# A change to a kernel

A Trainium2 kernel in raw Bass. Each change is traced through the code before it is run; then its result is given, and at the end why.

## The inputs

From the reference program:

~~~python
D_MODEL = 1024
BATCH = 1
SEQ = 1024
DEPTH = 1
CHUNK = 64
D_MIX = D_MODEL
A_WIDTH = 512
A_GROUPS = 4
A_GROUP_DIM = A_WIDTH // A_GROUPS
A_BLOCK = 128
B_HEADS = 8
B_HEAD_DIM = 64
B_WIDTH = B_HEADS * B_HEAD_DIM
B_KV_DIM = B_HEAD_DIM
IDX_HEADS = 8
IDX_DIM = 64
TOPK_MAX = 256
Q_BLOCK = 128
NORM_EPS = 1e-6
NEG = -1e30
IN_SIZES = (A_WIDTH, A_WIDTH, A_WIDTH,
            B_WIDTH, B_KV_DIM, B_KV_DIM, B_WIDTH,
            IDX_HEADS * IDX_DIM, IDX_DIM, IDX_HEADS)
D_IN = 3272
kernel_name = "hybrid_sgu_dsa_chunk_causal_block"
_drawn_inputs = setup_inputs
def setup_inputs(seed: int = 0) -> dict:
    key = jax.random.key(seed)
    ks = jax.random.split(key, 11)
    f32 = jnp.float32
    return {
        "x": jax.random.normal(ks[0], (BATCH, SEQ, D_MODEL), f32),
        "norm_gain": 1.0 + 0.02 * jax.random.normal(ks[1], (DEPTH, D_MODEL), f32),
        "w_in": jax.random.normal(ks[2], (DEPTH, D_MODEL, D_IN), f32) * D_MODEL ** -0.5,
        "sgu_norm_gain": 1.0 + 0.02 * jax.random.normal(ks[3], (DEPTH, A_WIDTH), f32),
        "sgu_w": jax.random.normal(ks[4], (DEPTH, A_GROUPS, A_BLOCK, A_BLOCK), f32) * A_BLOCK ** -0.5,
        "sgu_b": 1.0 + 0.1 * jax.random.normal(ks[5], (DEPTH, A_GROUPS, A_BLOCK), f32),
        "q_norm_gain": 1.0 + 0.02 * jax.random.normal(ks[6], (DEPTH, B_HEAD_DIM), f32),
        "k_norm_gain": 1.0 + 0.02 * jax.random.normal(ks[7], (DEPTH, B_HEAD_DIM), f32),
        "idx_k_norm_gain": 1.0 + 0.02 * jax.random.normal(ks[8], (DEPTH, IDX_DIM), f32),
        "branch_norm_gain": 1.0 + 0.02 * jax.random.normal(ks[9], (DEPTH, D_MIX), f32),
        "w_out": jax.random.normal(ks[10], (DEPTH, D_MIX, D_MODEL), f32) * D_MIX ** -0.5,
    }
def setup_inputs(seed=0):
    import zlib
    import numpy as np
    out = dict(_drawn_inputs(seed))
    spreads = {}
    factors = {'sgu_norm_gain': 8.0,
     'sgu_b': 2.994,
     'q_norm_gain': 8.0,
     'k_norm_gain': 8.0,
     'branch_norm_gain': 5.554}
    for name, (base, spread) in spreads.items():
        noise = np.random.default_rng([zlib.crc32(name.encode()), seed]).standard_normal(out[name].shape)
        drawn = base * np.exp(spread * noise) if base else spread * noise
        out[name] = __import__('jax').numpy.asarray(drawn.astype(out[name].dtype))
    for name, factor in factors.items():
        out[name] = (out[name] * factor).astype(out[name].dtype)
    return out
~~~

## The kernel

This version passes the check below. Parts that the changes do not touch are left out, as marked.

~~~python
from contextlib import ExitStack
import concourse.bass as bass
from concourse import mybir
F32 = mybir.dt.float32
F32R = mybir.dt.float32r
F16 = mybir.dt.float16
BF16 = mybir.dt.bfloat16
I32 = mybir.dt.int32
I8 = mybir.dt.int8
ALU = mybir.AluOpType
ACT = mybir.ActivationFunctionType
AX = mybir.AxisListType
P = 128
HALF = 64
BANK = 512
TOPK = 256
# ... lines 17 to 19 left out
def hybrid_block(nc, x, norm_gain, w_in, sgu_norm_gain, sgu_w, sgu_b, q_norm_gain, k_norm_gain,
                 idx_k_norm_gain, branch_norm_gain, w_out, out):
    _, S, D = x.shape
    T = S // P
# ... lines 24 to 26 left out
    DH = q_norm_gain.shape[1]
# ... lines 28 to 40 left out
    KVI, IQ, BQ, AV, AU, AZ, BZ, O1, O2 = range(9)
    chunk_src = {IQ: o_iq, AV: o_av, AU: o_au, AZ: o_az, BZ: o_bz, BQ: o_bq}
    def unit(c, t):
        return t if c == KVI else T * c + t - T0
    UNITS = unit(BZ, T - 1) + 1
    def keys(t):
        return P * (t + 1)
    ROUNDS_FROM = 2
    SPLIT = 5
# ... lines 50 to 52 left out
    with ctx:
        def psum(name, shape):
            return ctx.enter_context(nc.psum_tensor(name, shape, F32))
        def sem(name):
            return ctx.enter_context(nc.semaphore(name))
# ... lines 58 to 60 left out
        def place(name, shape, dt, at=None):
            n = size_of[dt]
            for s in shape[1:]:
                n *= s
            where = top[0] if at is None else at
            if at is None:
                top[0] = where + (n + 31) // 32 * 32
                assert top[0] <= nc.sbuf_usable_end, (name, top[0] - nc.sbuf_usable_end)
            return nc.alloc_sbuf_tensor_at(name, shape, dt, offset=where)
# ... lines 70 to 85 left out
        FREE = 4
# ... lines 87 to 120 left out
        nat = place("nat", [P, 2, BANK], F32)
# ... lines 122 to 128 left out
        yT = place("yT", [P, 4, P], F32, at=top[0])
        wT_sgu = place("wT_sgu", [P, G, P], F32)
        q_in = [place("q_in0", [P, B_W], F32, at=zone_k), place("q_in1", [P, B_W], F32, at=top[0])]
        vg_row = place("vg_row", [P, A_W], F32)
        gt = place("gt", [P, S], I8)
        eq = place("eq", [P, S], I8)
        x_sq = place("x_sq", [P, S], BF16, at=top[0])
        rank = place("rank", [P, S], F16)
        g_in = place("g_in", [P, KB], F32)
        g_out = place("g_out", [P, KB], F32)
        gq = place("gq", [P, 1], F32)
        gk = place("gk", [P, 1], F32)
        gik = place("gik", [P, 1], F32)
        bias_s = place("bias_s", [P, G], F32)
        q_scale = place("q_scale", [P, H], F32)
# ... lines 144 to 149 stand in the diff
        bn6 = place("bn6", [P, G, 6], F32)
        vstat = place("vstat", [P, G, 2], F32)
        vrstd = place("vrstd", [P, G], F32)
        ya_ms = place("ya_ms", [P, T, G], F32)
        ya_r = place("ya_r", [P, T, G], F32)
        cnt = place("cnt", [P, T], F32)
        sign_sum = place("sign_sum", [P, T - SPLIT], F32)
        succ = place("succ", [P, T], I32)
        delta = place("delta", [P, T], I32)
        cand = place("cand", [P, T], I32)
        room = place("room", [P, T], F32)
        qss = place("qss", [P, H], F32)
        qr = place("qr", [P, H], F32)
        negmax = place("negmax", [P, 2, H], F32)
        den = place("den", [P, 2, H], F32)
# ... lines 165 to 170 left out
        ps_proj = [psum(f"ps_proj{i}", [P, BANK]) for i in range(2)]
        ps_tp = [psum(f"ps_tp{i}", [P, BANK]) for i in range(2)]
        ps_lg = [psum(f"ps_lg{i}", [P, S]) for i in range(2)]
        ps_out, ps_pv = ps_proj
# ... lines 175 to 182 left out
        consts_loaded = sem("consts_loaded")
        sgu_loaded = sem("sgu_loaded")
        last_w_loaded = [sem(f"last_w_loaded{i}") for i in range(2)]
        setup_step = sem("setup_step")
        ident_ready = sem("ident_ready")
        dist_ready = sem("dist_ready")
        w_scaled = sem("w_scaled")
        w_hi_done = sem("w_hi_done")
        w_lo_done = sem("w_lo_done")
        xT_done = sem("xT_done")
        ss_done = sem("ss_done")
        ms_ready = sem("ms_ready")
        rstd_ready = sem("rstd_ready")
        x_hi_done = sem("x_hi_done")
# ... lines 197 to 202 stand in the diff
        khat_done = sem("khat_done")
        kvi_used = sem("kvi_used")
        kT_done = sem("kT_done")
        k_hi_done = sem("k_hi_done")
        k_lo_done = sem("k_lo_done")
        sguT_done = sem("sguT_done")
        sguT_copied = sem("sguT_copied")
        qiT_done = sem("qiT_done")
        qi_hi_done = sem("qi_hi_done")
        qi_lo_done = sem("qi_lo_done")
        logits_done = sem("logits_done")
        relu_done = sem("relu_done")
        score_acc = sem("score_acc")
        vstat_done = sem("vstat_done")
# ... lines 217 to 228 left out
        z_stored = [sem(f"z_stored{i}") for i in range(2)]
# ... lines 230 to 248 left out
        succ_wanted = sem("succ_wanted")
# ... lines 250 to 296 left out
        assert sum(STEPS_BZ) == KB * (T - FREE)
        last_units = {}
        for m in range(len(STEPS_BZ)):
            for n in range(sum(STEPS_BZ[:m]), sum(STEPS_BZ[:m + 1])):
                if n % KB == KB - 1:
                    last_units[m] = FREE + n // KB
# ... lines 303 to 332 left out
        def _(sp):
# ... lines 334 to 338 left out
            def load_w(c, k):
# ... lines 340 to 343 left out
                if c < O1:
                    src = w_in[0, P * k:P * (k + 1), chunk_src[c]:chunk_src[c] + BANK]
                else:
                    src = w_out[0, P * k:P * (k + 1), BANK * (c - O1):BANK * (c - O1 + 1)]
                sp.dma_start(stage[:, n % NSTAGE, :], src).then_inc(stage_loaded[n % NSTAGE], 16)
            def rows(t):
                return slice(P * t, P * (t + 1))
            def load_q(t):
                if t >= 2:
                    sp.wait_ge(qT_done, t - 1)
                sp.dma_start(q_in[t % 2][:, :], q_dram[rows(t), :]).then_inc(q_loaded[t % 2], 16)
# ... lines 355 to 383 left out
            def store_z(t):
                sp.wait_ge(proj_evac, unit(BZ, t) + 1)
                sp.dma_start(z_dram[P * t:P * (t + 1), :],
                             nat[:, unit(BZ, t) % 2, :]).then_inc(z_stored[t % 2], 16)
            def store_q(t):
                sp.wait_ge(q_normed, t + 1)
                sp.dma_start(q_dram[P * t:P * (t + 1), :],
                             nat[:, unit(BQ, t) % 2, :]).then_inc(q_stored[t % 2], 16)
# ... lines 392 to 398 left out
            for c in (AU, AZ, BZ):
# ... lines 400 to 407 left out
            def load_z(t):
                if t >= 2:
                    sp.wait_ge(y_gated, t - 1)
                sp.dma_start(z_in[t % 2], z_dram[rows(t), :].rearrange("p (k c) -> p k c", c=P)
                             ).then_inc(z_loaded[t % 2], 16)
            for t in range(T):
                if t == 0:
                    for k in range(NSTAGE):
                        load_w(O1, k)
                elif t + NSTAGE - 1 < KB:
                    load_w(O1, t + NSTAGE - 1)
# ... lines 419 to 426 left out
            def load_res(t):
# ... lines 428 to 431 left out
                sp.dma_start(res[t], x[0, rows(t), :].rearrange("p (k c) -> p k c", c=P)
                             ).then_inc(*res_signal(t))
            def store_out(t):
                sp.wait_ge(out_ready, 2 * (t + 1))
                sp.dma_start(out[0, rows(t), :].rearrange("p (k c) -> p k c", c=P),
                             res[t]).then_inc(out_stored, 16)
            sp.wait_ge(proj_done, UNITS)
# ... lines 439 to 442 left out
            for i in range(2):
                sp.wait_ge(z_stored[i], 16 * T // 2)
# ... lines 445 to 455 left out
            for n in range(2):
                sp.wait_ge(out_ready, 2 * T - 1 + n)
                sp.dma_start(out[0, rows(T - 1), BANK * n:BANK * (n + 1)].rearrange("p (k c) -> p k c", c=P),
# ... lines 459 to 461 left out
        def _(pool):
# ... lines 463 to 467 left out
            pool.tensor_tensor(fold[:, :], ident[:, 0:DH], ident[:, DH:P], ALU.add).then_inc(fold_ready, 1)
# ... lines 469 to 482 left out
            def scale_w(n):
# ... lines 484 to 494 left out
                if n == KB * O1:
                    pool.wait_ge(consts_loaded, CONSTS)
                gain = g_in if n < KB * O1 else g_out
                pool.tensor_scalar(raw, raw, gain[:, k:k + 1], 1.0, ALU.mult, ALU.mult).then_inc(w_scaled, 1)
# ... lines 499 to 502 left out
            def rstd_rows(t):
                pool.wait_ge(ss_done, t + 1)
                pool.tensor_scalar(rstd_x[:, t:t + 1], ss_x[:, t:t + 1], 1.0 / D, EPS, ALU.mult,
                                   ALU.add).then_inc(ms_ready, 1)
                pool.wait_ge(ms_ready, t + 1)
                pool.tensor_tensor(rstd_x[:, t:t + 1], rstd_x[:, t:t + 1], nhalf[:, 0:1],
                                   ALU.pow).then_inc(rstd_ready, 1)
            def k_rows(t):
                rows = kvi[:, t % 2, :]
                pool.wait_ge(proj_evac, unit(KVI, t) + 1)
                pool.tensor_copy(v_hl[:, t, 0:DH], rows[:, DH:NKV]).then_inc(kvi_used, 1)
                pool.tensor_scalar(idx_w[:, t, :], rows[:, NKV + DH:N0], IDX_SCALE, 1.0,
                                   ALU.mult, ALU.mult).then_inc(kvi_used, 1)
                pool.wait_ge(kvi_used, 3 * t + 1)
                pool.tensor_tensor(v_hl[:, t, DH:2 * DH], rows[:, DH:NKV], v_hl[:, t, 0:DH].bitcast(F32),
                                   ALU.subtract).then_inc(kvi_used, 1)
                pool.wait_ge(kstat_done, 2 * (t + 1))
                pool.tensor_scalar(krstd[:, t % 2, :], kstat[:, t % 2, 1:3], EPS, 1.0,
                                   ALU.add, ALU.mult).then_inc(kms_ready, 1)
                pool.wait_ge(kms_ready, t + 1)
                pool.tensor_tensor(krstd[:, t % 2, :], krstd[:, t % 2, :], nhalf[:, 0:2],
                                   ALU.pow).then_inc(krstd_done, 1)
            for n in range(KB):
                scale_w(n)
            rstd_rows(0)
            pool.wait_ge(dist_ready, 2)
            pool.memset(near[0:HALF, TOPK - HALF:TOPK], NEG).then_inc(dist_ready, 1)
            for t in range(T):
                if t + 1 < T:
# ... lines 532 to 537 stand in the diff
                if n + 2 != KB * O2 and n + 2 != KB * O2 + 1 and n + 2 < KB * (O2 + 1):
                    scale_w(n + 2)
            scale_w(KB * BQ)
            scale_w(KB * BQ + 1)
            for k in range(KB):
                next_block(KB * BQ + k)
            def av(t):
                pool.wait_ge(vstat_done, t + 1)
                pool.tensor_scalar(vrstd[:, :], vstat[:, :, 1], EPS, 1.0, ALU.add, ALU.mult).then_inc(veps_done, 1)
                pool.wait_ge(veps_done, t + 1)
                pool.tensor_tensor(vrstd[:, :], vrstd[:, :], nhalf[:, 0:G], ALU.pow).then_inc(vrstd_done, 1)
            def au(t):
                pool.wait_ge(proj_evac, unit(AU, t) + 1)
                pool.wait_ge(gate_ready, t + 1)
                pool.tensor_tensor(y_a[:, t, :], y_a[:, t, :], nat[:, unit(AU, t) % 2, :],
                                   ALU.mult).then_inc(ya_done, 1)
            def au_r(t):
                pool.wait_ge(ya_ms_done, t + 1)
                pool.tensor_scalar(ya_r[:, t, :], ya_ms[:, t, :], EPS, 1.0, ALU.add, ALU.mult).then_inc(ya_eps_done, 1)
                pool.wait_ge(ya_eps_done, t + 1)
                pool.tensor_tensor(ya_r[:, t, :], ya_r[:, t, :], nhalf[:, 0:G], ALU.pow).then_inc(ya_r_done, 1)
            def bq(t):
# ... lines 560 to 562 left out
                pool.tensor_scalar(qr[:, :], qss[:, :], 1.0 / DH, EPS, ALU.mult, ALU.add).then_inc(q_step, 1)
                pool.wait_ge(q_step, 3 * t + 1)
                pool.tensor_tensor(qr[:, :], qr[:, :], nhalf[:, :], ALU.pow).then_inc(q_step, 1)
                pool.wait_ge(q_step, 3 * t + 2)
                pool.tensor_tensor(qr[:, :], qr[:, :], q_scale[:, :], ALU.mult).then_inc(q_step, 1)
            for t in range(T):
                bq(t)
                next_block(KB * AV + t)
            for t in range(T):
                av(t)
                next_block(KB * AU + t)
            for t in range(T):
                next_block(KB * AZ + t)
                au(t)
                if t > 0:
                    au_r(t - 1)
            au_r(T - 1)
# ... lines 580 to 586 stand in the diff
            def finish_b(t):
                pool.wait_ge(y_half, 2 * (t + 1))
                pool.wait_ge(z_loaded[t % 2], 16 * (t // 2 + 1))
                if t >= 1:
                    pool.wait_ge(mixB_done, t)
                else:
                    pool.wait_ge(z_stored[1], 16 * T // 2)
                pool.tensor_tensor(yz[:, :].rearrange("p (k c) -> p k c", c=P), yb[t % 2], z_in[t % 2],
                                   ALU.mult).then_inc(y_gated, 1)
                pool.wait_ge(y_ss, t + 1)
                pool.tensor_scalar(yr[:, :], yss[:, :], 1.0 / DH, EPS, ALU.mult, ALU.add).then_inc(y_step, 1)
                pool.wait_ge(y_step, 2 * t + 1)
                pool.tensor_tensor(yr[:, :], yr[:, :], nhalf[:, :], ALU.pow).then_inc(y_step, 1)
            finish_b(0)
            scale_w(KB * O2)
# ... lines 602 to 607 left out
        def _(act):
            with nc.allow_non_contiguous_dma(reason="a gain as columns, 4 KiB"):
                act.dma_start(g_in[:, :], norm_gain[0].rearrange("(k p) -> p k", p=P)).then_inc(g_in_loaded, 16)
            def hi_w(n):
                c, k = divmod(n, KB)
                act.wait_ge(w_scaled, n + 1)
                if k == 0 and c >= 2:
                    act.wait_ge(proj_done, T if c == 2 else unit(c - 1, 0))
# ... lines 616 to 631 left out
            def evac_kvi(t):
                u = unit(KVI, t)
                act.wait_ge(proj_done, u + 1)
                act.wait_ge(rstd_ready, t + 1)
# ... lines 636 to 638 left out
                act.activation(kvi[:, t % 2, :], ps_proj[u % 2][:, 0:N0], ACT.Copy,
                               scale=rstd_x[:, t:t + 1]).then_inc(proj_evac, 1)
            def hi_k(t):
# ... lines 642 to 645 left out
                act.activation(k_hh[:, P * t:P * (t + 1)], slot[:, 0:P], ACT.Copy,
                               scale=gk[:, 0:1]).then_inc(k_hi_done, 1)
                act.activation(ki_hh[:, P * t:P * (t + 1)], slot[:, P:2 * P], ACT.Copy,
                               scale=gik[:, 0:1]).then_inc(k_hi_done, 1)
# ... lines 650 to 663 left out
            nat_free = {
# ... lines 665 to 668 left out
                BZ: lambda t: (z_stored[t % 2], 16 * (t // 2 + 1)),
                BQ: lambda t: (q_stored[t % 2], 16 * (t // 2 + 1)),
            }
            order = [(IQ, t) for t in range(T0, T)] + [(c, t) for c in (BQ, AV, AU, AZ, BZ) for t in range(T)]
            func = {IQ: ACT.Copy, AV: ACT.Gelu_apprx_tanh, AU: ACT.Gelu_apprx_tanh, AZ: ACT.Silu,
                    BZ: ACT.Silu, BQ: ACT.Copy}
            def evac(c, t):
                u = unit(c, t)
                act.wait_ge(proj_done, u + 1)
                i = order.index((c, t))
                if i >= 2:
                    pc, pt = order[i - 2]
                    act.wait_ge(*nat_free[pc](pt))
                if c == BQ:
                    if t == 0:
                        act.wait_ge(kT_done, T)
                    else:
                        act.wait_ge(q_ss, t)
                    act.activation(q_sq_tmp, ps_proj[u % 2][:, :], ACT.Square,
# ... lines 688 to 693 stand in the diff
                act.wait_ge(qiT_done, t - T0 + 1)
                for odd in range(2):
                    bank = ps_tp[tp_slot[("qi", t)]][HALF * odd:HALF * (odd + 1), :]
                    act.copy(qi_stack[t % 2][0:HALF, odd:H:2, :],
                             bank.rearrange("p (h s) -> p h s", h=H // 2)).then_inc(qi_hi_done, 1)
            def relus(t, n):
                for h in range(H):
                    if h == 2 and t + 1 < T:
                        hi_qi(t + 1)
                    if h == 4:
                        hi_w(n)
                    m = H * (t - T0) + h
                    act.wait_ge(logits_done, m + 1)
                    if m >= 2:
# ... lines 708 to 710 left out
            for t in range(T0, T):
# ... lines 712 to 715 left out
                evac(IQ, t)
# ... lines 717 to 726 left out
            counts = T - SPLIT
            def count_round(r):
                act.wait_ge(cand_ready, r + 1)
                for i, t in enumerate(range(SPLIT, T)):
                    if i == 2:
                        act.wait_ge(act_counted, counts * r + 1)
                    act.activation(ps_lg[i % 2][:, 0:keys(t)], score[:, sc_off[t]:sc_off[t] + keys(t)], ACT.Sign,
                                   bias=cand[:, t:t + 1].bitcast(F32), scale=-1.0,
                                   accum_out=sign_sum[:, i:i + 1]).then_inc(act_counted, 1)
            def v_scale(t):
                act.wait_ge(vhat_done, t + 1)
                act.wait_ge(vrstd_done, t + 1)
                for g in range(G):
                    cols = nat[:, unit(AV, t) % 2, P * g:P * (g + 1)]
                    last = act.activation(cols, cols, ACT.Copy, scale=vrstd[:, g:g + 1])
                last.then_inc(vgain_done, 1)
            rounds = list(range(32))
            for t in range(T):
                if t < 2:
                    relus(T - 2 + t, KB * AV + t)
                evac(BQ, t)
                if t >= 2:
                    w_and(BQ, t)
                if t >= ROUNDS_FROM:
                    count_round(rounds.pop(0))
            for c in (AV, AU, AZ, BZ):
                for t in range(T if c != BZ else FREE):
                    evac(c, t)
# ... lines 755 to 759 left out
            def hi_q(t):
# ... lines 761 to 763 left out
                for odd in range(2):
                    half = slice(HALF * odd, HALF * (odd + 1))
                    act.activation(q_stack[t % 2][0:HALF, odd:H:2, :],
                                   ps_tp[tp_slot[("q", t)]][half, :].rearrange("p (h s) -> p h s", h=H // 2),
                                   ACT.Copy, scale=gq[half, 0:1]).then_inc(q_hi_done, 1)
            def exps(t, h):
# ... lines 770 to 773 left out
                rows = probs[m % 2][:, 0:t + 1, :]
                act.activation(rows, rows, ACT.Exp,
                               bias=negmax[:, t % 2, h:h + 1], scale=-1.0,
# ... lines 777 to 798 left out
            def y_square(t):
# ... lines 800 to 802 left out
                else:
                    act.wait_ge(z_stored[0], 16 * T // 2)
                act.activation(ysq[:, :].rearrange("p (k c) -> p k c", c=P), yb[t % 2], ACT.Square).then_inc(y_sq, 1)
            def hi_mix(t):
                for g in range(2):
                    if t == 0 and g == 0:
                        act.wait_ge(w_lo_done, KB * O2)
                    elif t == T - 1 and g == 1 or 0 < t < T - 1:
                        act.wait_ge(out_acc, 2 * t)
                    act.wait_ge(mT_done, 2 * t + g + 1)
                    act.copy(mixT_hi[:, 4 * g:4 * (g + 1), :],
                             ps_tp[tp_slot[("m", t, g)]][:, :].rearrange("p (k s) -> p k s", k=4)
                             ).then_inc(m_hi_done, 1)
            hi_q(0)
            exps(0, 0)
            for t in range(T):
# ... lines 819 to 825 stand in the diff
                    if h == Q_AT and t + 1 < T:
                        hi_q(t + 1)
                    if h == 0 and t > 0:
                        copy_yT(t - 1, 1)
                    if h == 4:
                        copy_yT(t, 0)
                    hi_pT(t, h)
                    if m + 1 < T * H:
                        exps(*divmod(m + 1, H))
                    if W_FROM <= m < W_FROM + KB:
                        hi_w(KB * O2 + m - W_FROM)
                    if h == 2 and t > 0:
                        y_square(t - 1)
            copy_yT(T - 1, 1)
            y_square(T - 1)
            hi_mix(T - 1)
        @block.tensor
        def _(pe):
# ... lines 844 to 862 left out
            def project_block(c, t, k):
                u = unit(c, t)
                n = N0 if c == KVI else BANK
                if k == 0:
                    if c == KVI:
                        pe.wait_ge(x_lo_done, t + 1)
                    if u >= 2:
                        pe.wait_ge(proj_evac, u - 1)
# ... lines 871 to 873 left out
                rows = slice(P * t, P * (t + 1))
                for i, (a, b) in enumerate(((xT_hi, hi), (xT_lo, hi), (xT_hi, lo))):
                    mm = pe.matmul(ps_proj[u % 2][:, 0:n], a[:, k, rows], b[:, k, 0:n],
                                   start=(k == 0 and i == 0), stop=(k == KB - 1 and i == 2))
                if k == KB - 1:
                    mm.then_inc(proj_done, 1)
# ... lines 880 to 886 left out
            def four_pairs(bank, rows):
                for j in range(H // 2):
                    mm = pe.transpose(bank[:, P * j:P * (j + 1)], rows[:, P * j:P * (j + 1)], ident[:, :])
                return mm
            def qiT(t):
                pe.wait_ge(proj_evac, unit(IQ, t) + 1)
                four_pairs(tp(("qi", t)), nat[:, unit(IQ, t) % 2, :]).then_inc(qiT_done, 1)
# ... lines 894 to 938 left out
            def sgu(t):
# ... lines 940 to 942 left out
                for g in range(G):
                    mm = pe.matmul(bank[:, P * g:P * (g + 1)], wT_sgu[:, g, :],
                                   nat[:, unit(AV, t) % 2, P * g:P * (g + 1)], start=True, stop=True)
# ... lines 946 to 978 left out
            def pv(j):
                t, h = divmod(2 * j, H)
                pe.wait_ge(pT_lo_done, group_no(t, h + 1, t >= 4) + 1)
                if j == 4 * EARLY:
                    pe.wait_ge(proj_evac, UNITS)
# ... lines 984 to 1001 left out
            def mT(t, g):
# ... lines 1003 to 1005 left out
                for j in range(4):
                    rows = y_a[:, t, P * j:P * (j + 1)] if g == 0 else yb[t % 2][:, j, :]
                    mm = pe.transpose(bank[:, P * j:P * (j + 1)], rows, ident[:, :])
                mm.then_inc(mT_done, 1)
            def out_block(t, n, k):
                hi, lo = w_hi[(O1 + n) % 2], w_lo[(O1 + n) % 2]
# ... lines 1012 to 1015 left out
            def out_steps(t):
                for n in range(2):
                    for k in range(KB):
# ... lines 1019 to 1022 left out
                        if t == 0:
                            pe.wait_ge(w_lo_done, KB * (O1 + n) + k + 1)
                            if n == 0 and k == 0:
                                pe.wait_ge(proj_evac, UNITS)
# ... lines 1027 to 1029 left out
                        yield
            for t in range(T):
                project(AZ, t)
            for t in range(FREE):
                if t == 2:
                    qT(0)
                project(BZ, t)
            def last_projections():
                for t in range(FREE, T):
                    for k in range(KB):
                        project_block(BZ, t, k)
                        yield
            pe.wait_ge(act_counted, (T - SPLIT) * 32)
# ... lines 1043 to 1079 left out
            for blocks in (range(4), range(4, KB)):
                for n in range(2):
                    for k in blocks:
                        pe.wait_ge(m_lo_done, 2 * T - 1 + (k >= 4))
                        last = out_block(T - 1, n, k)
                    if k == KB - 1:
                        last.then_inc(out_acc, 1)
        @block.vector
        def _(dve):
            steps = [0]
            def then(ins):
                steps[0] += 1
                ins.then_inc(dve_step, 1)
                dve.wait_ge(dve_step, steps[0])
            def lo_x(t):
                dve.wait_ge(x_hi_done, t + 1)
                rows = slice(P * t, P * (t + 1))
                dve.tensor_tensor(xT_lo[:, :, rows], ps_lg[t % 2][:, :].rearrange("p (k s) -> p k s", k=KB),
                                  xT_hi[:, :, rows].bitcast(F32), ALU.subtract).then_inc(x_lo_done, 1)
            def k_stats(t):
                rows = kvi[:, t % 2, :]
                dve.wait_ge(proj_evac, unit(KVI, t) + 1)
                if t >= 2:
                    dve.wait_ge(krstd_done, t - 1)
                then(dve.bn_stats(bn6[:, 0, :], rows[:, NKV:NKV + DH]))
                dve.bn_aggr(kstat[:, t % 2, 0:2], bn6[:, 0, :]).then_inc(kstat_done, 1)
                dve.tensor_tensor_reduce(bn_tmp, rows[:, 0:DH], rows[:, 0:DH], 1.0 / DH, 0.0, ALU.mult,
                                         ALU.add, kstat[:, t % 2, 2:3]).then_inc(kstat_done, 1)
            def k_norm(t):
                rows = kvi[:, t % 2, :]
# ... lines 1110 to 1113 left out
                dve.tensor_scalar(khat[:, 0, :, :], twice(rows[:, 0:DH]), krstd[:, t % 2, 1:2], None,
                                  ALU.mult).then_inc(khat_done, 1)
                dve.tensor_scalar(khat[:, 1, :, :], twice(rows[:, NKV:NKV + DH]), kstat[:, t % 2, 0:1],
                                  krstd[:, t % 2, 0:1], ALU.subtract, ALU.mult).then_inc(khat_done, 1)
            def lo_k(t):
# ... lines 1119 to 1121 left out
                dve.scalar_tensor_tensor(out=k_ll[:, cols], in0=bank[:, 0:P], scalar=gk[:, 0:1],
                                         in1=k_hh[:, cols].bitcast(F32), op0=ALU.mult, op1=ALU.subtract)
                dve.scalar_tensor_tensor(out=ki_ll[:, cols], in0=bank[:, P:2 * P], scalar=gik[:, 0:1],
                                         in1=ki_hh[:, cols].bitcast(F32), op0=ALU.mult,
                                         op1=ALU.subtract).then_inc(k_lo_done, 1)
            dve.wait_ge(dist_ready, 1)
            dve.scalar_tensor_tensor(out=negdist[:, :], in0=dist_i[:, :], scalar=-1.0, in1=dist_i[:, :],
                                     op0=ALU.mult, op1=ALU.min)
            dve.scalar_tensor_tensor(out=near[:, :], in0=dist_i[:, S - TOPK:S], scalar=-1.0,
                                     in1=dist_i[:, S - TOPK:S], op0=ALU.mult,
# ... lines 1132 to 1162 left out
            def sum_heads(t):
                row = score[:, sc_off[t]:sc_off[t] + keys(t)]
                for h in range(H):
# ... lines 1166 to 1170 left out
                    if h == 0:
                        dve.wait_ge(kvi_used, 3 * T)
                        dve.tensor_scalar(row, r, idx_w[:, t, 0:1], None, ALU.mult).then_inc(score_acc, 1)
                    else:
                        dve.wait_ge(score_acc, m)
                        dve.scalar_tensor_tensor(out=row, in0=r, scalar=idx_w[:, t, h:h + 1], in1=row,
                                                 op0=ALU.mult, op1=ALU.add).then_inc(score_acc, 1)
                dve.wait_ge(score_acc, H * (t - T0 + 1))
                then(dve.memset(row[0:HALF, keys(t) - HALF:keys(t)], NEG))
# ... lines 1180 to 1191 left out
            cand_f = cand[:, :].bitcast(F32)
# ... lines 1193 to 1195 left out
            def count_tile(t, against=cand):
# ... lines 1197 to 1202 left out
                return dve.tensor_scalar(hits[n % len(hits)][:, 0:keys(t)], score[:, sc_off[t]:sc_off[t] + keys(t)],
                                         against[:, t:t + 1].bitcast(F32), None, ALU.is_ge, ALU.add,
                                         accum_out=cnt[:, t:t + 1]).then_inc(tile_counted, 1)
            def settle(b, tiles):
                c, d = cand[:, tiles], delta[:, tiles]
# ... lines 1208 to 1211 left out
            def too_few(b, counts, d, limit, op):
                return dve.tensor_scalar(d, counts, limit, -1.0 if b == 31 else float(1 << b), op, ALU.mult)
            def step_first(b):
                for t in range(T0, SPLIT):
                    count_tile(t)
                dve.wait_ge(tile_counted, counted[0])
                then(too_few(b, cnt[:, T0:SPLIT], delta[:, T0:SPLIT], TOPK - 0.5, ALU.is_lt))
                then(settle(b, slice(T0, SPLIT)))
            def step_last(b):
                dve.wait_ge(act_counted, (T - SPLIT) * (32 - b))
                for i, t in enumerate(range(SPLIT, T)):
                    last = too_few(b, sign_sum[:, i:i + 1], delta[:, t:t + 1], keys(t) - 2.0 * TOPK + 1.0,
                                   ALU.is_gt)
                then(last)
                settle(b, slice(SPLIT, T)).then_inc(cand_ready, 1)
# ... lines 1227 to 1237 stand in the diff
                then(dve.tensor_tensor(succ[:, last], succ[:, last], delta[:, last], ALU.bitwise_and))
                then(dve.tensor_tensor(cand[:, last], cand[:, last], succ[:, last], ALU.bitwise_xor))
            def select(t):
                row = score[:, sc_off[t]:sc_off[t] + keys(t)]
                thr = cand_f[:, t:t + 1]
                n = keys(t)
                if selected[0]:
                    dve.wait_ge(mask_ready, selected[0])
                dve.wait_ge(tile_counted, counted[0])
                selected[0] += 1
                dve.tensor_scalar(gt[:, 0:n], row, thr, None, ALU.is_gt, ALU.add, accum_out=cnt[:, t:t + 1])
                yield
                then(dve.tensor_scalar(eq[:, 0:n], row, thr, None, ALU.is_equal))
                then(dve.tensor_scalar(room[:, t:t + 1], cnt[:, t:t + 1], -1.0, float(TOPK), ALU.mult, ALU.add))
                yield
                then(dve.tensor_tensor_scan(rank[:, 0:n], eq[:, 0:n], eq[:, 0:n], 0.0, ALU.add, ALU.max))
                yield
                then(dve.scalar_tensor_tensor(out=eq[:, 0:n], in0=rank[:, 0:n], scalar=room[:, t:t + 1],
                                              in1=eq[:, 0:n], op0=ALU.is_le, op1=ALU.mult))
                yield
                then(dve.scalar_tensor_tensor(out=gt[:, 0:n], in0=gt[:, 0:n], scalar=-1.0, in1=eq[:, 0:n],
                                              op0=ALU.add, op1=ALU.add))
                yield
                dve.scalar_tensor_tensor(out=row, in0=gt[:, 0:n], scalar=-NEG, in1=negdist[:, S - n:S],
                                         op0=ALU.mult, op1=ALU.add).then_inc(mask_ready, 1)
            def av_stats(t):
                rows = nat[:, unit(AV, t) % 2, :]
                dve.wait_ge(proj_evac, unit(AV, t) + 1)
                for g in range(G):
                    last = dve.bn_stats(bn6[:, g, :], rows[:, P * g:P * (g + 1)])
                then(last)
                if t > 0:
                    dve.wait_ge(vgain_done, t)
                for g in range(G):
                    last = dve.bn_aggr(vstat[:, g, :], bn6[:, g, :])
                last.then_inc(vstat_done, 1)
            def av_norm(t):
                rows = nat[:, unit(AV, t) % 2, :]
                dve.wait_ge(vstat_done, t + 1)
                for g in range(G):
                    cols = rows[:, P * g:P * (g + 1)]
                    last = dve.scalar_tensor_tensor(out=cols, in0=cols, scalar=vstat[:, g, 0:1],
                                                    in1=vg_row[:, P * g:P * (g + 1)],
                                                    op0=ALU.subtract, op1=ALU.mult)
                last.then_inc(vhat_done, 1)
            def gate(t):
                dve.wait_ge(sgu_done, t + 1)
                dve.tensor_tensor(y_a[:, t, :].rearrange("p (g c) -> p g c", g=G),
                                  ps_tp[tp_slot[("sgu", t)]][:, :].rearrange("p (g c) -> p g c", g=G),
                                  bias_s[:, :].unsqueeze(2).broadcast_to([P, G, P]),
                                  ALU.add).then_inc(gate_ready, 1)
            def ya_square(t):
                dve.wait_ge(ya_done, t + 1)
                for g in range(G):
                    cols = y_a[:, t, P * g:P * (g + 1)]
                    last = dve.tensor_tensor_reduce(ya_tmp[:, g, :], cols, cols, 1.0 / P, 0.0, ALU.mult, ALU.add,
                                                    ya_ms[:, t, g:g + 1])
                last.then_inc(ya_ms_done, 1)
            def mix_a(t):
                dve.wait_ge(proj_evac, unit(AZ, t) + 1)
                dve.wait_ge(ya_r_done, t + 1)
                for g in range(G):
                    cols = slice(P * g, P * (g + 1))
                    last = dve.scalar_tensor_tensor(out=y_a[:, t, cols], in0=y_a[:, t, cols],
                                                    scalar=ya_r[:, t, g:g + 1],
                                                    in1=nat[:, unit(AZ, t) % 2, cols],
                                                    op0=ALU.mult, op1=ALU.mult)
                last.then_inc(mixA_done, 1)
            def q_norm(t):
                heads = nat[:, unit(BQ, t) % 2, :].rearrange("p (h d) -> p h d", h=H)
                dve.wait_ge(proj_evac, unit(BQ, t) + 1)
                dve.wait_ge(q_step, 3 * t + 3)
                dve.tensor_tensor(heads, heads, qr[:, :].unsqueeze(2).broadcast_to([P, H, DH]),
                                  ALU.mult).then_inc(q_normed, 1)
            def q_sums(t):
                dve.wait_ge(q_sq, t + 1)
                if t > 0:
                    dve.wait_ge(q_step, 3 * t)
                dve.tensor_reduce(qss[:, :], q_sq_tmp.rearrange("p (h d) -> p h d", h=H), AX.X,
# ... lines 1317 to 1330 stand in the diff
            for t in range(T):
                if t == 0:
                    sum_heads(T - 2)
                    then(dve.memset(cand[:, :].bitcast(F32), 0.0))
                if t == 1:
                    sum_heads(T - 1)
                    dve.memset(delta[:, T - 1:T], 0).then_inc(cand_ready, 1)
                q_sums(t)
                background(True, False)
                q_norm(t)
                background(False, t >= ROUNDS_FROM)
            for t in range(T):
                av_stats(t)
                av_norm(t)
                if t > 0:
                    gate(t - 1)
                background(True, True)
            for t in range(T):
                if t == 0:
                    gate(T - 1)
                ya_square(t)
                background(True, True)
            for t in range(T):
                mix_a(t)
# ... lines 1355 to 1361 stand in the diff
                    half = slice(HALF * odd, HALF * (odd + 1))
                    dve.scalar_tensor_tensor(
                        out=q_stack[t % 2][HALF:P, odd:H:2, :],
                        in0=ps_tp[tp_slot[("q", t)]][half, :].rearrange("p (h s) -> p h s", h=H // 2),
                        scalar=gq[half, 0:1], in1=q_stack[t % 2][0:HALF, odd:H:2, :].bitcast(F32),
                        op0=ALU.mult, op1=ALU.subtract).then_inc(q_lo_done, 1)
            def bias_max(t, h):
                m = head_no(t, h)
                dve.wait_ge(s_done, m + 1)
                if m >= 2:
                    dve.wait_ge(pT_done, group_no(*last_group(m - 2)) + 1)
                if t < T0:
                    d = near[:, TOPK - keys(t):TOPK]
                else:
                    if h == 0:
# ... lines 1377 to 1379 left out
                dve.tensor_tensor_reduce(probs[m % 2][:, 0:t + 1, :], blocks(ps_lg[m % 2][:, 0:keys(t)]), blocks(d),
                                         -(2.0 ** -(h + 1)), BIG, ALU.add, ALU.min,
# ... lines 1382 to 1393 left out
            def y_rows(t, half):
# ... lines 1395 to 1398 left out
                rows = yb[t % 2][:, 2 * half:2 * half + 2, :].rearrange("p k (a d) -> p k a d", d=DH)
                dve.wait_ge(exp_done, H * t + 4 * (half + 1))
                dve.reciprocal(rden[:, heads], den[:, t % 2, heads]).then_inc(rden_done, 1)
                dve.wait_ge(yT_done, n + 1)
                dve.wait_ge(rden_done, n + 1)
                dve.tensor_tensor(
                    rows, ps_tp[tp_slot[("y", t, half)]][:, 0:B_W // 2].rearrange("p (k a d) -> p k a d", a=2, d=DH),
                    rden[:, heads].rearrange("p (k a) -> p k a", a=2).unsqueeze(3).broadcast_to([P, 2, 2, DH]),
                    ALU.mult).then_inc(y_half, 1)
            def mix_b(t):
                dve.wait_ge(y_gated, t + 1)
                dve.wait_ge(y_step, 2 * (t + 1))
                dve.tensor_tensor(yb[t % 2].rearrange("p k (a d) -> p k a d", d=DH),
                                  yz[:, :].rearrange("p (k a d) -> p k a d", a=2, d=DH),
                                  yr[:, :].rearrange("p (k a) -> p k a", a=2).unsqueeze(3).broadcast_to(
                                      [P, 4, 2, DH]), ALU.mult).then_inc(mixB_done, 1)
            def y_sums(t):
                dve.wait_ge(y_sq, t + 1)
                dve.tensor_reduce(yss[:, :], ysq[:, :].rearrange("p (h d) -> p h d", h=H), AX.X,
                                  ALU.add).then_inc(y_ss, 1)
# ... lines 1419 to 1421 left out
                dve.tensor_tensor(mixT_lo[:, part, :],
                                  ps_tp[tp_slot[("m", t, g)]][:, :].rearrange("p (k s) -> p k s", k=4),
                                  mixT_hi[:, part, :].bitcast(F32), ALU.subtract).then_inc(m_lo_done, 1)
            def add_res(t, n):
                dve.wait_ge(out_acc, 2 * t + n + 1)
                if n == 0:
                    if t < T - 1:
                        dve.wait_ge(res_loaded, 16 * (t + 1))
                    else:
                        dve.wait_ge(last_res_loaded, 16)
                half = res[t][:, 4 * n:4 * n + 4, :]
                dve.tensor_tensor(half, out_bank(t, n).rearrange("p (k c) -> p k c", c=P), half, ALU.add).then_inc(out_ready, 1)
            lo_q(0)
            bias_max(0, 0)
            bias_max(0, 1)
# ... lines 1437 to 1442 stand in the diff
                        y_rows(t - 1, 1)
                    if h == 1 and t > 1:
                        add_res(t - 2, 0)
                    if h == 6 and t > 1:
                        add_res(t - 2, 1)
                    if h == MIX_AT and t > 0:
                        lo_mix(t - 1, 0)
                        lo_mix(t - 1, 1)
                    if h == Q_AT and t + 1 < T:
                        lo_q(t + 1)
                    if m + 2 < T * H:
                        if t < 4:
                            bias_max(*divmod(m + 2, H))
                    lo_pT(t, h)
                    if t >= 4 and m + 2 < T * H:
                        bias_max(*divmod(m + 2, H))
                    if h == 2 and t > 0:
                        y_sums(t - 1)
                    if h == 4 and t > 0:
                        mix_b(t - 1)
                    if h % 2:
                        next(late, None)
            y_rows(T - 1, 1)
            y_sums(T - 1)
            add_res(T - 2, 0)
            mix_b(T - 1)
            lo_mix(T - 1, 0)
            add_res(T - 2, 1)
            lo_mix(T - 1, 1)
            add_res(T - 1, 0)
            add_res(T - 1, 1)
_INS = ["x", "norm_gain", "w_in", "sgu_norm_gain", "sgu_w", "sgu_b", "q_norm_gain", "k_norm_gain",
        "idx_k_norm_gain", "branch_norm_gain", "w_out"]
_OUTS = [((1, 1024, 1024), "float32")]
def kernel(**inputs):
    import numpy as _np
    import concourse.bacc as _bacc
    from concourse import mybir as _mybir
    from concourse.bass_utils import run_bass_kernel_spmd as _run
# ... lines 1482 to 1494 left out
~~~

## The check

Each version is built for the chip and then run in the instruction-level simulator with its race detector on. The run must end, and the outputs must be finite and agree with the reference within bounds. A version can fail by a data race, a semaphore race, a deadlock, NaN or inf, wrong values, a read of memory that it has not written, or a refusal by the build. The simulator fills memory that was never written with NaN and refuses most reads of bytes that still belong to an earlier tile.

## Change 1, to the kernel above

~~~diff
--- before.py
+++ after.py
@@ -144,6 +144,7 @@
         nhalf = place("nhalf", [P, H], F32)
         ss_x = place("ss_x", [P, T], F32)
         rstd_x = place("rstd_x", [P, T], F32)
+        nrstd_x = place("nrstd_x", [P, T], F32)
         kstat = place("kstat", [P, 2, 4], F32)
         krstd = place("krstd", [P, 2, 2], F32)
         idx_w = place("idx_w", [P, T, H], F32)
@@ -197,6 +198,8 @@
         x_lo_done = sem("x_lo_done")
         proj_done = sem("proj_done")
         proj_evac = sem("proj_evac")
+        nrstd_ready = sem("nrstd_ready")
+        z_exp = sem("z_exp")
         kstat_done = sem("kstat_done")
         kms_ready = sem("kms_ready")
         krstd_done = sem("krstd_done")
@@ -532,6 +535,8 @@
                     rstd_rows(t + 1)
                 scale_w(KB + t)
                 k_rows(t)
+            pool.wait_ge(rstd_ready, T)
+            pool.tensor_scalar(nrstd_x[:, :], rstd_x[:, :], -1.0, 1.0, ALU.mult, ALU.mult).then_inc(nrstd_ready, 1)
             pool.wait_ge(w_lo_done, 2 * KB)
             def next_block(n):
                 split_w(n)
@@ -580,7 +585,7 @@
             for c in (BZ, O1):
                 for t in range(T):
                     next_block(KB * c + t)
-                    if (c, t) == (O1, ROUNDS_FROM):
+                    if (c, t) == (O1, ROUNDS_FROM - 1):
                         pool.wait_ge(succ_wanted, 1)
                         pool.tensor_tensor(succ[:, SPLIT:T], cand[:, SPLIT:T], delta[:, SPLIT:T],
                                            ALU.add).then_inc(succ_ready, 1)
@@ -688,6 +693,13 @@
                                    scale=rstd_x[:, t:t + 1]).then_inc(q_sq, 1)
                 act.activation(nat[:, u % 2, :], ps_proj[u % 2][:, :], func[c],
                                scale=rstd_x[:, t:t + 1]).then_inc(proj_evac, 1)
+            def exp_z(t):
+                u = unit(BZ, t)
+                act.wait_ge(proj_done, u + 1)
+                act.wait_ge(nrstd_ready, 1)
+                act.wait_ge(z_stored[t % 2], 16 * (t // 2))
+                act.activation(nat[:, u % 2, :], ps_proj[u % 2][:, :], ACT.Exp,
+                               scale=nrstd_x[:, t:t + 1]).then_inc(z_exp, 1)
             def hi_qi(t):
                 if t >= T0 + 2:
                     act.wait_ge(logits_done, H * (t - T0 - 1))
@@ -819,7 +831,7 @@
                 for h in range(H):
                     m = head_no(t, h)
                     if m in last_units:
-                        evac(BZ, last_units[m])
+                        exp_z(last_units[m])
                         w_and(BZ, last_units[m])
                     if h == MIX_AT and t > 0:
                         hi_mix(t - 1)
@@ -1227,11 +1239,10 @@
                 dve.wait_ge(cand_ready, 33 - b)
             def after_ties():
                 last = slice(SPLIT, T)
-                dve.tensor_scalar(delta[:, last], cand[:, last], 31, 1, ALU.arith_shift_right,
-                                  ALU.bitwise_or).then_inc(succ_wanted, 1)
                 dve.wait_ge(succ_ready, 1)
                 for t in range(SPLIT, T):
                     count_tile(t, succ)
+                    yield
                 dve.wait_ge(tile_counted, counted[0])
                 then(dve.tensor_tensor(succ[:, last], succ[:, last], cand[:, last], ALU.bitwise_xor))
                 then(dve.tensor_scalar(delta[:, last], cnt[:, last], TOPK - 0.5, -1.0, ALU.is_ge, ALU.mult))
@@ -1317,14 +1328,15 @@
                                   ALU.add).then_inc(q_ss, 1)
             work = {"first": list(range(31, -1, -1)), "last": list(range(31, -1, -1)),
                     "tiles": list(range(T0, T))}
-            LATE = 5
+            LATE = 4
             def background(first, last):
                 if first and work["first"]:
                     step_first(work["first"].pop(0))
                 if last and work["last"]:
                     step_last(work["last"].pop(0))
                     if not work["last"]:
-                        after_ties()
+                        dve.tensor_scalar(delta[:, SPLIT:T], cand[:, SPLIT:T], 31, 1, ALU.arith_shift_right,
+                                          ALU.bitwise_or).then_inc(succ_wanted, 1)
                 if not work["first"] and work["tiles"] and (work["tiles"][0] < SPLIT or not work["last"]):
                     for _ in select(work["tiles"].pop(0)):
                         pass
@@ -1355,7 +1367,24 @@
                 background(True, True)
             while work["tiles"][0] < LATE:
                 background(True, True)
-            late = (step for t in range(LATE, T) for step in select(t))
+            def late_steps():
+                for t in range(LATE, SPLIT):
+                    yield from select(t)
+                    yield
+                yield from after_ties()
+                yield
+                for t in range(SPLIT, T):
+                    yield from select(t)
+                    yield
+            late = late_steps()
+            def silu_z(t):
+                u = unit(BZ, t)
+                rows = nat[:, u % 2, :]
+                dve.wait_ge(z_exp, t - FREE + 1)
+                then(dve.tensor_scalar(rows, rows, 1.0, None, ALU.add))
+                then(dve.reciprocal(rows, rows))
+                dve.scalar_tensor_tensor(out=rows, in0=ps_proj[u % 2][:, :], scalar=rstd_x[:, t:t + 1], in1=rows,
+                                         op0=ALU.mult, op1=ALU.mult).then_inc(proj_evac, 1)
             def lo_q(t):
                 for odd in range(2):
                     dve.wait_ge(q_hi_done, 2 * t + odd + 1)
@@ -1437,6 +1466,8 @@
             for t in range(T):
                 for h in range(H):
                     m = head_no(t, h)
+                    if m in last_units:
+                        silu_z(last_units[m])
                     if h == YT_AT[0]:
                         y_rows(t, 0)
                     if h == YT_AT[1] and t > 0:
~~~

### Trace

1. The diff in order.
- SBUF gains `nrstd_x` [P, T] F32; semaphores gain `nrstd_ready` and `z_exp`.
- Pool: after the `k_rows` loop, writes `nrstd_x = -rstd_x`.
- Pool: the `succ_wanted` wait and the `succ` add move from block (O1, 2) to (O1, 1).
- ACT: new `exp_z`, from `ps_proj[u % 2]` to `nat[:, u % 2, :]`, increments `z_exp`; it replaces `evac(BZ, ...)` for the late units.
- DVE: `after_ties` loses its `succ_wanted` instruction and gains yields.
- DVE: `LATE` goes from 5 to 4; `background` issues the `succ_wanted` instruction when `work["last"]` empties.
- DVE: `late_steps` runs select(4), `after_ties`, then select(5..7).
- DVE: new `silu_z` finishes each late unit and increments `proj_evac`.

2. `nrstd_x`. Is it written before it is read? Pool waits `rstd_ready` >= T = 8, so all eight columns of `rstd_x` have landed, then writes `nrstd_x` and increments `nrstd_ready`. ACT waits `nrstd_ready` >= 1 before the Exp. It takes 8 * 4 = 32 bytes per partition, exactly one rounded place. DVE reads `rstd_x` after `z_exp`, which follows `nrstd_ready` and `rstd_ready`. This closes.

3. `nat` slot reuse. For t = 4, `act.wait_ge(z_stored[0], 16 * (4 // 2))` is 32, so the stores of t = 0 and t = 2 are complete; unit BZ,2 was the earlier holder of that slot. For t = 5, `z_stored[1]` >= 32 covers t = 1 and 3. For t = 7, 48 covers 1, 3, 5. The store of t = 6 waits `proj_evac` >= unit(BZ, 6) + 1, now incremented by DVE's final write. No overwrite is possible here.

4. PSUM and `proj_evac`. ACT reads `ps_proj[u % 2]`; DVE reads the same bank only after `dve.wait_ge(z_exp, t - FREE + 1)`, that is 1 for t = 4 and 4 for t = 7. PE rewrites the bank after `proj_evac` >= u - 1, which needs DVE's final instruction. ACT's own `proj_evac` increments end at BZ,3 and precede `z_exp` on ACT, whose queue the Trainium skill (PSUM page) calls strict FIFO, so the increments from two engines keep their order.

5. `silu_z` arithmetic. exp(-z), plus 1, reciprocal, times z gives z * sigmoid(z). Each dependent DVE step is wrapped in `then`, which waits on `dve_step`; the last has one PSUM tensor input and one SBUF input. The VectorE write is to SBUF. Values near unit normal do not overflow exp. Legal and finite.

6. `succ_wanted`. Who increments it now? Only `background`, inside `if last and work["last"]:` followed by `if not work["last"]:`. It therefore needs 32 pops of `work["last"]`. The calls must be counted.
- BQ loop: `background(True, False)` pops first 8 times; `background(False, t >= ROUNDS_FROM)` with ROUNDS_FROM = 2 pops last for t = 2..7, 6 times.
- AV loop: 8 calls of (True, True): first 16, last 14.
- AU loop: first 24, last 22.
- AZ loop: first 32, last 30.
So `work["last"]` still holds two entries, b = 1 and b = 0, after the four loops.

7. The `while` loop. `work["tiles"]` is `list(range(T0, T))`. T0's own line is left out, but `near` is indexed `TOPK - keys(t):TOPK` for t < T0, with TOPK = 256 and keys(1) = 256, and selection begins past 256 keys, which gives T0 = 2. In the final AZ call, first has just become empty, so tile 2 < SPLIT is selected; tiles are [3, 4, 5, 6, 7].
With the old LATE = 5, the loop ran for tile 3 (last 31) and tile 4 (last 32), which emptied the list and ran `after_ties`. This exact fit agrees with T0 = 2.
With LATE = 4, `work["tiles"][0]` = 3 < 4 gives one call: `step_last(1)`, last 31, select(3). Then `work["tiles"][0]` = 4, and the loop ends. `step_last(0)` is never emitted and neither is the `succ_wanted` instruction.

8. Could something later drain the list? `late_steps` calls only `select` and `after_ties`; the head loop calls `next(late, None)` and never `background`. The removed line in `after_ties` was the only other `succ_wanted` increment. Nothing printed supplies it.

9. What then stops? ACT's last round r = 31 waits `cand_ready` >= 32. The count is 1 from the delta memset plus 31 from `step_last`, so 32; ACT finishes and PE passes `act_counted` >= 3 * 32 = 96. The attention loop starts.
DVE calls `next(late)` at odd h. select(4) yields 5 times, then the extra yield follows its last instruction, so six calls cover it. The seventh call, at t = 1, h = 5, enters `after_ties` and issues `dve.wait_ge(succ_ready, 1)`.
Pool, at block (O1, 1), issues `pool.wait_ge(succ_wanted, 1)` before the add that carries `succ_ready`. The semaphore stays 0, so Pool stops; DVE then stops at `succ_ready`.

10. Does the moved Pool position matter? At (O1, 1) or (O1, 2) the wait has no producer, so its place does not alter the result. Pool's `finish_b` calls come afterward and never run. ACT and PE then run out of work, since `lo_pT` and `bias_max` no longer arrive.

11. The remaining place is `silu_z` standing before `y_rows` at step m. Whether PE's projection of step m first waits on a DVE item of the same step rests on left-out PE lines. It adds no certain fault.

12. Weighing. The new PSUM sharing and slot reuse close by `z_exp`, `z_stored` and `proj_evac`. The missing 32nd pop is decided while the instruction streams are emitted and holds on every schedule: `succ_wanted` is waited on and never incremented. The missing bit-0 refinement would also spoil the threshold, but the hang comes before any output check. The forecast is a deadlock.

Verdict before the run: it deadlocks (chance of passing: 4 in 100).

### Result

The version deadlocked.

~~~text
DeadlockException: Deadlock detected!
simulate(): machine quiescent with 28 timeline(s) still parked — deadlock:
  core 0 I-1727: parked on SemWait { wait: SyncWait { sync_type: semaphore, id: 117, ant_name: Some("w_scaled"), wait_mode: sem_ge_imm, wait_value: Some(61), wait_reg: None }, receive_overhead_ns: 8 }
  core 0 I-290: parked on SemWait { wait: SyncWait { sync_type: semaphore, id: 119, ant_name: Some("w_lo_done"), wait_mode: sem_ge_imm, wait_value: Some(59), wait_reg: None }, receive_overhead_ns: 0 }
  core 0 I-4118: parked on SemWait { wait: SyncWait { sync_type: semaphore, id: 179, ant_name: Some("exp_done"), wait_mode: sem_ge_imm, wait_value: Some(4), wait_reg: None }, receive_overhead_ns: 12 }
  core 0 I-7119: parked on SemWait { wait: SyncWait { sync_type: semaphore, id: 175, ant_name: Some("q_hi_done"), wait_mode: sem_ge_imm, wait_value: Some(3), wait_reg: None }, receive_overhead_ns: 7 }
[cut]
~~~

## Trying a fix

Steps 7 and 8 found it. Pool, blocked on `succ_wanted` after block 57, never reaches `scale_w(60)`, so the `w_scaled` wait for 61 is likely ACT's `hi_w(60)`. DVE's `lo_q(1)` then lacks `q_hi_done` 3. `step_last(0)` must run without `background` also taking tile 4.

~~~diff
--- before.py
+++ after.py
@@ -1338,5 +1338,5 @@
                         dve.tensor_scalar(delta[:, SPLIT:T], cand[:, SPLIT:T], 31, 1, ALU.arith_shift_right,
                                           ALU.bitwise_or).then_inc(succ_wanted, 1)
-                if not work["first"] and work["tiles"] and (work["tiles"][0] < SPLIT or not work["last"]):
+                if not work["first"] and work["tiles"] and work["tiles"][0] < LATE:
                     for _ in select(work["tiles"].pop(0)):
                         pass
@@ -1366,5 +1366,5 @@
                 mix_a(t)
                 background(True, True)
-            while work["tiles"][0] < LATE:
+            while work["last"] or work["tiles"][0] < LATE:
                 background(True, True)
             def late_steps():
@@ -1376,5 +1376,4 @@
                 for t in range(SPLIT, T):
                     yield from select(t)
-                    yield
             late = late_steps()
             def silu_z(t):
~~~

Two loop calls now empty `last`, issue `succ_wanted`, and leave tile 4 to `late_steps`. The hang hid a second fault: mask 7 came at call 28, in t = 6, h = 7, after `bias_max(7, 0)` at h = 6. Without the last loop's extra yield it comes at call 26, at h = 3. What remains is whether the left-out `hits` buffers are free that late, and the left-out PE order around `silu_z`. Chance of passing: 70 in 100.

The patched version passed the check.

The pass bears out that the first two hunks cure the hang: the 32nd pop is emitted, and tile 4 is left to `late_steps`. The second fault is read from the printed call order, not proven; the lines in which `bias_max` takes its mask for t >= T0 are left out. The pass clears the doubts over `hits` and PE's order; the patched version was not run on a chip. It gives up the spacing call after each of tiles 5 to 7.

## Why change 1 failed

The rule comes from the code: a wait needs an emitted increment, and an increment that stands behind an emptied list needs every pop that empties it. Before the change, `LATE = 5` forced the second loop call, and `after_ties` held the increment itself. In the printed order, a tile's mask also has to be issued before `bias_max` first uses it. A chip would hang too; the Trainium skill's hang page names unsatisfiable semaphore waits.

The trace in hindsight. Steps 6 to 8 decided it. Step 9 gets the stopping order wrong: it has the seventh late call, "at t = 1, h = 5", reached, and "DVE then stops at `succ_ready`". The `q_hi_done` wait of 3 fits `lo_q(1)`, issued at t = 0, before that seventh call. Step 10 says "ACT and PE then run out of work, since `lo_pT` and `bias_max` no longer arrive"; ACT is instead parked on `w_scaled`, starved by Pool. Step 7 inferred T0 = 2 from printed uses, because the line that sets it is left out; the arithmetic fits. Step 11's doubt over `silu_z` is settled for the simulator, since the patched version keeps it. The trace did not compare the late calls with the issue of `bias_max(7, 0)`, so it missed the order that the third hunk mends.

To carry over. When a constant that bounds a work-draining loop changes while a semaphore's only increment sits behind an emptied list, count the pops made at build time against the list's length, and follow the starved engine's other outputs to see who stops first.
